# A change to a kernel

A Trainium2 kernel in raw Bass. Each change is traced through the code before it is run; then its result is given, and at the end why.

## The inputs

From the reference program:

~~~python
D_MODEL = 1024
BATCH = 1
SEQ = 256
DEPTH = 2
HEAD_DIM = 64
HG_HEADS = 4
HG_WIDTH = HG_HEADS * HEAD_DIM
HG_CHUNK = 64
ATT_HEADS = 8
ATT_KV_HEADS = 2
ATT_WIDTH = ATT_HEADS * HEAD_DIM
ATT_KV_WIDTH = ATT_KV_HEADS * HEAD_DIM
WINDOW = 128
ROPE_THETA = 10000.0
SG_GROUPS = 4
SG_WIDTH = SG_GROUPS * HEAD_DIM
SG_CHUNK = 128
MIX_WIDTH = HG_WIDTH + ATT_WIDTH + SG_WIDTH
IN_SPLITS = (HG_WIDTH, HG_WIDTH, HG_WIDTH, HG_WIDTH,
             ATT_WIDTH, ATT_KV_WIDTH, ATT_KV_WIDTH,
             SG_WIDTH, SG_WIDTH)
IN_WIDTH = sum(IN_SPLITS)
D_FF = 2816
PLE_DIM = 256
N_NORMS = 8
EPS = 1e-6
MASK_VALUE = -1e30
LB_FLOOR = 1e-30
N_META = 16
N_A_LAYERS = DEPTH // 2
N_B_LAYERS = DEPTH - N_A_LAYERS
CONV_W = 3
N_HEADS = 8
QK_NOPE_DIM = 128
QK_ROPE_DIM = 64
V_DIM = 128
Q_RANK = 384
KV_RANK = 256
Q_BLOCK = 128
N_GROUPS = 8
EXPERTS_PER_GROUP = 8
N_EXPERTS = N_GROUPS * EXPERTS_PER_GROUP
TOP_K_IN_GROUP = 2
D_EXPERT = 256
EXPERT_BLOCK = 128
NORM_EPS = 1e-6
def setup_inputs(seed=0):
    out = dict(first_inputs(seed))
    for name, value in second_inputs(seed + 1).items():
        if name != "x":
            out[name + "_2"] = value
    return out
def setup_inputs(seed=0):
    import zlib
    import numpy as np
    out = dict(_drawn_inputs(seed))
    spreads = {}
    factors = {'attn_sinks': 4.041,
     'norm_mix_g_2': 3.59,
     'norm_ffn_g_2': 3.805,
     'kv_norm_g_2': 8.0,
     'ckv_norm_g_2': 8.0,
     'cq_norm_g_2': 8.0,
     'final_norm_g_2': 2.827}
    for name, (base, spread) in spreads.items():
        noise = np.random.default_rng([zlib.crc32(name.encode()), seed]).standard_normal(out[name].shape)
        drawn = base * np.exp(spread * noise) if base else spread * noise
        out[name] = __import__('jax').numpy.asarray(drawn.astype(out[name].dtype))
    for name, factor in factors.items():
        out[name] = (out[name] * factor).astype(out[name].dtype)
    return out
~~~

## The kernel

This version passes the check below. Parts that the changes do not touch are left out, as marked.

~~~python
from contextlib import ExitStack
import numpy as np
import concourse.bass as bass
from concourse import mybir
F32 = mybir.dt.float32
I32 = mybir.dt.int32
ALU = mybir.AluOpType
ACT = mybir.ActivationFunctionType
AX = mybir.AxisListType
P = 128
D = 1024
KD = D // P
SEQ = 256
DEPTH = 2
META = 16
T2 = META + SEQ
EPS = 1e-6
SLOTS = 4
UNIT = 6144
PART = UNIT // 3
# ... lines 21 to 26 left out
NE = 64
BLK = 32
TOPK = 2
GROUP = SLOTS
MAX_BLOCKS = NE + (T2 * TOPK) // BLK
MAX_GROUPS = -(-MAX_BLOCKS // GROUP)
# ... lines 33 to 36 left out
NH2 = 8
# ... lines 38 to 43 left out
def const_table():
    p = np.arange(P)[:, None].astype(np.float64)
    c = np.arange(P)[None, :].astype(np.float64)
    parts, at, n = [], {}, 0
# ... lines 48 to 50 left out
        at[name] = (n, a.shape[1])
# ... lines 52 to 61 left out
    first, parts, first_n, n = parts, [], n, 0
# ... lines 63 to 83 left out
NCONST = CONSTS.shape[1]
NCONST2 = CONSTS2.shape[1]
# ... lines 86 to 88 left out
         "hgrn_lb_logits"]
def expert_parts(gate, up, down):
    layers, experts = gate.shape[:2]
# ... lines 92 to 98 stand in the diff
def by_partition(w, k):
    return np.ascontiguousarray(w.reshape(k, P, -1).transpose(1, 0, 2).reshape(P, -1))
def mla_parts(dkv, dq, ukv, uq):
    rope = dkv[:, KV_RANK:]
    down = np.concatenate([dkv[:, :KV_RANK], rope, rope], 1)
    heads = uq.reshape(Q_RANK, NH2, P + ROPE2)
    up = np.concatenate([x.reshape(Q_RANK, -1) for x in (heads[:, :, :P], heads[:, :, P:])], 1)
    return by_partition(down, KD), by_partition(dq, KD), by_partition(ukv, 2), by_partition(up, 3)
# ... lines 107 to 111 left out
def row_starts(shapes):
    at, n = {}, 0
    for name in ROWS2:
        at[name] = n
        n += int(np.prod(shapes[name])) // P
    return at, n
ARENA = 16128
LEVELS_AT = CONST_AT["levels"][0]
assert CONST_AT["upto"][0] == LEVELS_AT - 512
class Semaphores:
    def __init__(self, sem):
# ... lines 123 to 145 left out
        self.pe_step = sem("pe_step")
# ... lines 147 to 220 left out
        self.mla_scores = sem("mla_scores")
        self.mla_probs = sem("mla_probs")
        self.mla_probs_turned = sem("mla_probs_turned")
        self.mla_probsT = sem("mla_probsT")
        self.mla_pv = sem("mla_pv")
        self.mla_lat_copied = sem("mla_lat_copied")
        self.mla_masked = sem("mla_masked")
class MoeSemaphores:
    def __init__(self, sem):
        self.onehot_ready = sem("onehot_ready")
        self.selected = sem("selected")
        self.xgT_ready = sem("xgT_ready")
        self.hid_turned = sem("hid_turned")
        self.hidT_ready = sem("hidT_ready")
        self.silu = sem("silu")
        self.hidden = sem("hidden")
        self.y_copied = sem("y_copied")
        self.weights_ready = sem("weights_ready")
        self.dn_loaded = sem("dn_loaded")
        self.dn_used = sem("dn_used")
        self.combined = sem("combined")
        self.added = sem("added")
def build(nc, A, out):
    ctx = ExitStack()
    with ctx:
        def sb(name, shape, dt=F32):
            return ctx.enter_context(nc.sbuf_tensor(name, shape, dt))
        S = Semaphores(lambda name: ctx.enter_context(nc.semaphore(name)))
        S_mla = [ctx.enter_context(nc.semaphore(f"mla_loaded{i}")) for i in range(5)]
        unit_loaded = [ctx.enter_context(nc.semaphore(f"unit_loaded{i}")) for i in range(SLOTS)]
        unit_free = [ctx.enter_context(nc.semaphore(f"unit_free{i}")) for i in range(SLOTS)]
        ring = sb("ring", [P, SLOTS, UNIT])
        h = sb("h", [P, 3, D])
        xn = sb("xn", [P, 3, D])
        xT = sb("xT", [P, KD, T2])
        const = sb("const", [P, NCONST])
        mixed_rows = sb("mixed_rows", [P, 1088])
# ... lines 258 to 261 left out
        arena = sb("arena", [P, ARENA])
        PS = ctx.enter_context(nc.psum_tensor("PS", [P, 8, 512], F32))
        rowsf = rows[:, :, :].rearrange("p a b -> p (a b)")
# ... lines 265 to 294 left out
        sgw = sb("sgw", [P, 4, P])
# ... lines 296 to 343 left out
        def xcol(t):
            return slice(META + P * t, META + P * (t + 1)) if t < 2 else slice(0, META)
# ... lines 346 to 398 left out
        def slot_w(slot, k, w):
            return ring[:, slot, 0:k * w].rearrange("p (k w) -> p k w", k=k)
# ... lines 401 to 427 left out
        def cols(name, n, first=0):
            return gT2[:, G2[name] + first:G2[name] + first + n]
        def several(name, n):
            return [[ctx.enter_context(nc.semaphore(f"moe{i}_{name}{j}")) for j in range(n)] for i in range(DEPTH)]
        slot_free = [ctx.enter_context(nc.semaphore(f"slot_free{j}")) for j in range(SLOTS)]
        gu_loaded, gu_used = several("gu_loaded", 2), several("gu_used", 2)
        HALF = KD // 2
        LAST_BANK = (6, 0, 2)
        M = [MoeSemaphores(lambda name: ctx.enter_context(nc.semaphore(f"moe{i}_{name}"))) for i in range(DEPTH)]
# ... lines 437 to 471 left out
        sl = arena[:, 4080:4336]
        hid2 = arena[:, 11456:11712]
        hidT = take(5936, [2, P])
        ysb = arena[:, 6704:7728]
        weightsT = arena[:, 7728:7728 + T2]
        weights_, weights1 = take(8000, [3, P]), take(8400, [3, P])
# ... lines 478 to 508 stand in the diff
            table = {}
            for i in range(DEPTH):
# ... lines 511 to 519 stand in the diff
        rope_rows_ = take(0, [2, T2])
        rsb, ksb, qsb = [arena[:, 544 + T2 * i:544 + T2 * (i + 1)] for i in range(3)]
        latsq = take(1360, [5, T2])
        ropetmp = take(2720, [2, 2, T2])
        ckvT = take(3808, [2, T2])
        cqT = take(4352, [3, T2])
        krT = arena[:, 5296:5296 + T2]
        qrT = take(5568, [NH2 // 2, T2])
# ... lines 528 to 530 left out
        prob = [take(at, [2, T2]) for at in (10064, 10608, 11152, 0)]
        probT = [take(at, [2, 3, P]) for at in (544, 1312, 2720, 3488)]
        eps_ms = small[:, 192:195]
        STEPS = [(t, p) for t in range(2) for p in range(4)]
        NS = len(STEPS)
        Q = slice(META, T2)
        PROBS0, OUT0, PAIR0 = 2 * DEPTH, 2 * DEPTH, 3 * DEPTH
        def bank_set(s):
# ... lines 539 to 559 stand in the diff
                for i in range(pieces):
# ... lines 561 to 586 stand in the diff
            pe.wait_ge(S.mla_normed, n)
            for t in range(tiles):
                r = META if t == 2 else P
                last = nc.tensor.matmul(PS[:, 7, xcol(t)], lhsT=cst("ones")[0:r, :], rhs=diagm[0:r, t, 0:r], start=True, stop=True)
            last.then_inc(S.mla_turned, 1)
        def mla_sums(pe, first, n, tiles=3):
            pe.wait_ge(S.mla_lat_copied, first + n)
            for t in range(tiles):
                r = META if t == 2 else P
                for m in range(n):
                    last = nc.tensor.matmul(PS[0:r, 7, 500 + t:501 + t], lhsT=latsq[:, first + m, xcol(t)],
                                            rhs=cst("ones")[:, 0:1], start=m == 0, stop=m == n - 1)
            last.then_inc(S.mla_turned, 1)
        def mla_pe(pe):
            mm = nc.tensor.matmul
            for n in range(2):
# ... lines 603 to 612 stand in the diff
                last.then_inc(S.mla_down_done, 1)
            pe.wait_ge(S_mla[0], 16 * MLA_LOADS[0])
            pe.wait_ge(S.h2T_vec, H2T_VEC[2] + 5)
            for m in range(3):
                down(dkv, xT2, m, m)
# ... lines 618 to 620 left out
            pe.wait_ge(S_mla[1], 16 * MLA_LOADS[1])
# ... lines 622 to 635 left out
            pe.wait_ge(S_mla[2], 16 * MLA_LOADS[2])
# ... lines 637 to 644 left out
            for t in range(3):
                w = META if t == 2 else P
                for hf in range(2):
                    b = bank_of()
                    for k in range(2):
                        last = mm(PS[0:w, b, :], lhsT=ckvT[:, k, xcol(t)], rhs=ukv[:, k, 4 * hf:4 * hf + 4, P:2 * P],
# ... lines 651 to 653 left out
            pe.wait_ge(S_mla[3], 16 * (HALVES_LOADS[0] + MLA_LOADS[3]))
            pe.drain().then_inc(slot_free[2], 1)
            def q_rope(pair):
# ... lines 657 to 670 stand in the diff
                q_head(2 * pair)
                q_head(2 * pair + 1)
            def scores(s):
# ... lines 674 to 689 left out
                last.then_inc(S.mla_scores, 1)
            def probs_turn(s):
# ... lines 692 to 697 left out
                last.then_inc(S.mla_probs_turned, 1)
            def outputs(s):
                (t, p), b = STEPS[s], bank_set(s)
                pe.wait_ge(S.mla_probsT, s + 1)
                pieces = keys(t)[1]
                for i in range(2):
                    hd = 2 * p + i
                    for n_, c in enumerate(pieces):
                        ck = META if c == 2 else P
                        last = mm(PS[:, b, i * P:(i + 1) * P], lhsT=val[0:ck, c, hd * P:(hd + 1) * P],
                                  rhs=probT[s % 4][0:ck, i, c, :], start=n_ == 0, stop=n_ == len(pieces) - 1)
                last.then_inc(S.mla_pv, 1)
            def projected(t, n, pair):
                pe.wait_ge(S.attT_ready, OUT0 + STEPS.index((t, pair)) + 1)
                if pair == 0:
                    if t == 0:
                        pe.wait_ge(S_mla[4], 16 * MLA_LOADS[4])
                        pe.wait_ge(S.mla_roped, NH2 // 2)
# ... lines 716 to 722 stand in the diff
            queries(1)
            scores(0)
            queries(2)
# ... lines 726 to 731 left out
            pe.drain().then_inc(slot_free[3], 1)
# ... lines 733 to 755 left out
            pe.drain().then_inc(slot_free[0], 1)
            projected(1, 1, 3)
            pe.drain().then_inc(slot_free[1], 1)
# ... lines 759 to 761 left out
        def mla_act(act):
            a_ = nc.scalar
            act.dma_start(rope_rows_, A["mla_rope"].rearrange("p (a b) -> p a b", a=2)).then_inc(S.const2_loaded, 16)
# ... lines 765 to 778 left out
            def copy(dst, w, cols_):
# ... lines 780 to 782 left out
                a_.activation(dst, PS[0:w, bank, cols_], ACT.Copy).then_inc(S.mla_copied, 1)
# ... lines 784 to 830 left out
        def mla_vec(dve):
# ... lines 832 to 883 left out
            def roped(pair):
                dve.wait_ge(S.qk_turned, PAIR0 + pair + 1)
# ... lines 886 to 888 left out
                v_.tensor_tensor(qrT[:, pair, Q], tmp[:, 0, Q], tmp[:, 1, Q], ALU.add).then_inc(S.mla_roped, 1)
            scale = (P + ROPE2) ** -0.5
            def masked(s):
                (t, p), b, c = STEPS[s], bank_set(s), 2 * (s % 4)
                dve.wait_ge(S.mla_scores, s + 1)
# ... lines 894 to 926 left out
        def second_weights(sp, load):
# ... lines 928 to 936 left out
            for a, b in ((2, 5), (5, 8)):
                sp.dma_start(conv_out_b[:, a - 2:b - 2], w[:, a:b, 512:1024]).then_inc(S.final_loaded, 16)
            groups = experts(sp, 0)
# ... lines 940 to 1022 stand in the diff
            def fetched(g, in_halves):
                es = [sp.value_load(eid[0:1, bass.ds(g * GROUP + j, 1)], min_val=0, max_val=NE - 1) for j in range(GROUP)]
# ... lines 1025 to 1042 stand in the diff
        def second_pool(pool, rstd, power):
            for r in range(28, 34):
                rstd(r, 3)
# ... lines 1046 to 1200 left out
        def moe_act(act, i, r):
# ... lines 1202 to 1223 left out
            def group(g):
                act.wait_ge(gu_used[i][1], g * GROUP + GROUP)
                act.wait_ge(M[i].hidden, g + 1)
                a_.activation(sl, PS[:, 2, 0:DE], ACT.Silu).then_inc(M[i].silu, 1)
                act.wait_ge(M[i].hid_turned, g + 1)
                a_.activation(weightsT[:, 0:width], PS[:, 4, 0:width], ACT.Copy)
                a_.activation(hidT, PS[:, 3, 0:2 * P].rearrange("p (f c) -> p f c", f=2), ACT.Copy).then_inc(M[i].hidT_ready, 1)
                for n in range(2):
                    act.wait_ge(M[i].dn_used, g * 2 * GROUP + GROUP * (n + 1))
                    a_.activation(ysb[:, 512 * n:512 * n + 512], PS[:, 4 + n, :], ACT.Copy).then_inc(M[i].y_copied, 1)
# ... lines 1234 to 1280 left out
        def moe_vec(dve, i, r):
# ... lines 1282 to 1451 left out
            final = dve.value_load(ng_last[0:1, 0:1], min_val=NE // GROUP - 1, max_val=MAX_GROUPS - 1)
            def group(g, is_last):
                dve.wait_ge(M[i].y_copied, 2 * g + 2)
                weights()
                settle()
                if is_last:
                    add_outputs(g, (0, 1))
                else:
                    selection()
                dve.wait_ge(M[i].silu, g + 1)
                v_.tensor_tensor(hid2, sl, PS[:, 2, DE:2 * DE], ALU.mult).then_inc(M[i].hidden, 1)
                if not is_last:
                    add_outputs(g)
                elif nt == 3:
                    add_outputs(g, (2,))
                if not is_last:
                    gathered(g + 1)
# ... lines 1469 to 1471 left out
            for c in range(2):
                for t in range(nt):
                    dve.wait_ge(M[i].combined, nt * groups + nt * c + t + 1)
                    w = META if t == 2 else P
                    part = h[0:w, t, 512 * c:512 * c + 512]
# ... lines 1477 to 1479 left out
        def second_pe(pe, loaded, dense):
# ... lines 1481 to 1487 left out
            for x in range(KD):
# ... lines 1489 to 1505 left out
                if j == 1:
                    pe.drain().then_inc(slot_free[slot], 1)
# ... lines 1508 to 1515 left out
        def dense_rows(src, w, bank, t, width, kk, at=0):
# ... lines 1517 to 1521 left out
        def moe_pe(pe, i):
# ... lines 1523 to 1535 left out
            last.then_inc(S.pe_step, 1)
# ... lines 1537 to 1539 left out
            last.then_inc(S.pe_step, 1)
            warm(3)
            def select(n, ks, first=False):
                if ks[0] == 0 and not first:
                    pe.wait_ge(M[i].onehot_ready, nt - 1 + n)
                for k in ks:
                    for t in range(nt):
# ... lines 1547 to 1549 left out
                        bank, at = (7 * (k // 2), k % 2) if first else (k // HALF, k % HALF)
# ... lines 1551 to 1557 left out
            def combine(n, t, bank=6, adds=None):
                w = META if t == 2 else P
                if bank == 6:
                    pe.wait_ge(M[i].added, nt * n + (t if adds is None else adds) + 1)
# ... lines 1562 to 1567 left out
            def hidden_turn(g):
                pe.wait_ge(M[i].hidden, g + 2)
                for f in range(2):
                    last = nc.tensor.transpose(PS[:, 3, f * P:(f + 1) * P], hid2[:, f * P:(f + 1) * P], ident)
                pe.wait_ge(M[i].weights_ready, g + 1)
                for t in range(nt):
# ... lines 1574 to 1606 stand in the diff
                                last.then_inc(M[i].dn_used, 1)
            def first_group():
                gate_up(0, 0, 0)
                select(1, HIGH[:1])
                pe.wait_ge(S.vec_step, 4 * i + 4)
                mm(PS[:, 7, 0:32], lhsT=cst("ones")[0:NE, :], rhs=cmpe[0:NE, :], start=True, stop=True).then_inc(S.pe_step, 1)
                select(1, HIGH[1:])
                gate_up(0, 1, 0)
                select(2, LOW)
                hidden_turn(0)
# ... lines 1617 to 1623 stand in the diff
                    combine(g, 2, 6, 1)
# ... lines 1625 to 1647 stand in the diff
                def weighted(c, tiles):
                    for t in tiles:
# ... lines 1650 to 1660 stand in the diff
            pe.sem_inc(M[i].combined, nt)
            first_group()
            for g in range(1, WRITTEN[i]):
                written_out(g)
# ... lines 1665 to 1675 stand in the diff
            sp.dma_start(const[:, 0:CONST_FIRST], A["const_table"][:, 0:CONST_FIRST]).then_inc(S.const_loaded, 16)
            sp.dma_start(gT1[:, :], A["norm_gains"].rearrange("l n (k c) -> (l n k) c", c=P)).then_inc(S.const_loaded, 16)
            sp.dma_start(h[:, 0:2, :], x_in).then_inc(S.h_loaded, 16)
            def load(use, slot, parts):
                assert len(parts) == 3
                sp.wait_ge(unit_free[slot], use + 1)
                for dst, src in parts:
                    sp.dma_start(dst, src).then_inc(unit_loaded[slot], 16)
            def load_first(parts, signals):
                for (dst, src), signal in zip(parts, signals):
                    sp.dma_start(dst, src).then_inc(signal, 16)
            def kparts(slot, w, c0, n, splits=(0, 3, 6, 8)):
                dst = slot_w(slot, KD, n)
                src = w.rearrange("o (k p) f -> p (o k) f", p=P)
# ... lines 1690 to 1698 left out
            def ffn(l, u0, gu, down):
                gu, down = A[gu][bass.ds(l, 1)], A[down][bass.ds(l, 1)]
                first = l == u0 == 0
# ... lines 1702 to 1731 left out
            for t in range(2):
                sp.wait_ge(S.out_ready, t + 1)
                sp.dma_start(out.rearrange("o (t p) d -> p (o t) d", p=P)[:, t:t + 1, :], xn[:, t:t + 1, :]).then_inc(S.out_stored, 16)
            sp.wait_ge(S.out_stored, 32)
        @block.gpsimd
        def _(pool):
# ... lines 1738 to 1742 left out
            def power(n, dst, src, count):
                pool.wait_ge(S.ms_ready, n + 1)
                nc_.tensor_tensor(dst, src, cst("minus_half")[:, 0:count], ALU.pow).then_inc(S.rstd_ready, 1)
            for l in range(DEPTH):
                pool.wait_ge(S.h_upd, 4 * l + 1)
                pool.sem_inc(S.pad, 1)
                n0 = POWS * l
                power(n0, rsh, msh, 2)
                for i in range(4):
                    nc_.dma_start(rows[:, i, :], A["norm_gains"][bass.ds(l, 1), 2 * i + 1, :].to_broadcast([P, D])).then_inc(S.rows_loaded, 16)
                nc_.dma_start(sgw[:, :, :], A["sg_spatial_w"][bass.ds(l, 1)].rearrange("o g t s -> t (o g) s")).then_inc(S.rows_loaded, 16)
                with nc.allow_non_contiguous_dma(reason="512 words"):
                    nc_.dma_start(sgb[:, :], A["sg_spatial_b"][bass.ds(l, 1)].rearrange("o g t -> t (o g)")).then_inc(S.rows_loaded, 16)
# ... lines 1756 to 1774 left out
        def _(act):
# ... lines 1776 to 1940 left out
            for name in ROWS2:
# ... lines 1942 to 1944 left out
                src = ap.rearrange(f"{dims} (k c) -> ({dims} k) c", c=P) if dims else ap.rearrange("(k c) -> k c", c=P)
# ... lines 1946 to 1963 left out
        def _(dve):
# ... lines 1965 to 1973 left out
            def post(l, i, n0, factor, src, made=None):
                b = 4 * l + i
                def half(v, u):
# ... lines 1977 to 2113 left out
            def ffn_post(l, i, n0, m):
                b = 4 * l + i
                def half(v, u):
# ... lines 2117 to 2159 left out
            def mixer(l):
# ... lines 2161 to 2214 left out
                def rotated(n, ts, c0, heads, place):
# ... lines 2216 to 2219 left out
                    size = nt * heads * 32
# ... lines 2221 to 2231 left out
                def place_q(t):
                    def place(e, a, b, op):
# ... lines 2234 to 2327 left out
            def ple(l):
# ... lines 2329 to 2331 left out
                def half(u):
# ... lines 2333 to 2371 left out
        def _(pe):
# ... lines 2373 to 2391 left out
            def loaded(use, slot):
# ... lines 2393 to 2472 left out
                def down(d, p):
                    bank, a, b = down_operands(d)[p]
                    return mm(PS[:, bank, :], lhsT=a, rhs=b, start=d == 0, stop=d == FF_UNITS - 1, skip_group_check=True)
# ... lines 2476 to 2542 left out
            def mixer(l):
                QF, AKV, AQ, HH, SU = range(U_IN, U_IN + 5)
                def arrived(u):
                    loaded(USES * l + u // SLOTS, u % SLOTS)
# ... lines 2547 to 2573 left out
                def level(i):
# ... lines 2575 to 2579 left out
                    for hd in range(4):
# ... lines 2581 to 2583 left out
                        qs = lev[rows_, i % 2, c, :] if i < 8 else qT[rows_, c, :]
# ... lines 2585 to 2603 left out
                def scores(i):
# ... lines 2605 to 2609 left out
                    qs = slice(0, P) if i == 0 else slice(P, 2 * P)
                    for n in range(8 if i == 0 else 4):
                        g, j = (n % 2, n // 2) if i == 0 else (i - 1, n)
                        r = slice(64 * g, 64 * g + 64)
                        at = 4 * g + j if i == 0 else j
# ... lines 2615 to 2695 left out
                def mixed(t, n, ks):
                    wo = slot_w((U_OUT + n) % SLOTS, KD, 512)
# ... lines 2698 to 2798 left out
~~~

## The check

Each version is built for the chip and then run in the instruction-level simulator with its race detector on. The run must end, and the outputs must be finite and agree with the reference within bounds. A version can fail by a data race, a semaphore race, a deadlock, NaN or inf, wrong values, a read of memory that it has not written, or a refusal by the build. The simulator fills memory that was never written with NaN and refuses most reads of bytes that still belong to an earlier tile. The race detector takes semaphore waits and drains, with what follows from them, as order. Queue order serves between TensorE's matmuls and transposes, except in the row-tile case below; on another engine it does not order a compute instruction's write after an earlier compute instruction's read, whatever the distance. It also counts as data races, when nothing orders them, two engines on one PSUM bank and 32-partition quadrant, reads included; two matmuls from different row tiles of one tiling mode into one bank and quadrant; and two Pool instructions in which different Q7 cores both read or both write the same 16 partitions, the cores being counted from each operand's start partition. A wait on an engine's compute instruction covers its earlier compute instructions. Most reads of SBUF or PSUM bytes last written under another tensor's name are refused, padding included.

## Change 1, to the kernel above

~~~diff
--- before.py
+++ after.py
@@ -92,7 +92,7 @@
     gu = np.stack([w.reshape(layers, experts, P, 2, 4, 256) for w in (gate, up)], 5)
     gu = gu.transpose(0, 1, 3, 2, 4, 5, 6).reshape(layers, experts, 2, P, PART)
     dn = down.reshape(layers, experts, 2, P, D).transpose(0, 1, 3, 2, 4).reshape(layers, experts, 1, P, PART)
-    return np.ascontiguousarray(np.concatenate([gu, dn], 2))
+    return np.ascontiguousarray(np.concatenate([gu, dn], 2).transpose(0, 2, 3, 1, 4))
 def w_out_rows(w):
     heads = w[:, 256:768].reshape(DEPTH, 2, 4, HD, D).transpose(0, 2, 1, 3, 4).reshape(DEPTH, 512, D)
     return np.ascontiguousarray(np.concatenate([w[:, 0:256], heads, w[:, 768:1024]], 1))
@@ -478,31 +478,52 @@
         wgt = {i: arena[:, 8864 + 4 * i:8867 + 4 * i] for i in range(2)}
         def chunks_of(v):
             return [v[:, 512 * q:512 * q + 512] for q in range(v.shape[1] // 512)]
-        RING = [[chunks_of(ring[:, j, PART * n:PART * (n + 1)]) for j in range(GROUP)] for n in range(3)]
-        AHEAD = [chunks_of(xT[:, :, :].rearrange("p k t -> p (k t)")[:, 0:PART]), chunks_of(rowsf[:, 1024:1024 + PART]),
-                 chunks_of(arena[:, 8896:8896 + PART]),
-                 chunks_of(const[:, LEVELS_AT:LEVELS_AT + 1024]) + [sgw[:, :, :].rearrange("p g t -> p (g t)"), arena[:, 10944:11456]]]
-        SPARE = [chunks_of(mixed_rows[:, 0:1024]) + [const[:, LEVELS_AT - 512:LEVELS_AT], rowsf[:, 3072:3584]],
-                 [rowsf[:, 3584:4096], arena[:, 0:512], arena[:, 5424:5936], arena[:, 6192:6704]],
-                 chunks_of(h[:, 2, :]) + chunks_of(xn[:, 2, :])]
-        MORE = [chunks_of(arena[:, 11712:11712 + PART]), chunks_of(arena[:, 13760:15296]) + [arena[:, 15552:16064]]]
-        ROUTING = chunks_of(arena[:, 576:576 + PART])
-        CYCLE = [RING[0] + RING[1] + RING[2] + [MORE[0], AHEAD[3]] + SPARE[3 - i:] + SPARE[:2]
-                 + [AHEAD[1], AHEAD[2], MORE[1], AHEAD[0], ROUTING] for i in (0, 1)]
-        WRITTEN = (7, 5)
-        UNITS = 3 * GROUP
+        ringf = ring[:, :, :].rearrange("p s w -> p (s w)")
+        def ring_parts(n, j0, j1):
+            return ringf[:, (GROUP * n + j0) * PART:(GROUP * n + j1) * PART]
+        class Place:
+            def __init__(self, *pieces):
+                self.pieces = pieces
+                self.chunks = [c for v in pieces for c in chunks_of(v)]
+                assert len(self.chunks) == PART // 512
+            def first(self, x):
+                return 512 * sum(len(chunks_of(v)) for v in self.pieces[:x])
+        RING = [[Place(ring_parts(n, j, j + 1)) for j in range(GROUP)] for n in range(3)]
+        WHOLE = [Place(arena[:, 11712:11712 + PART]), Place(rowsf[:, 1024:1024 + PART]), Place(arena[:, 8896:8896 + PART]),
+                 Place(xT[:, :, :].rearrange("p k t -> p (k t)")[:, 0:PART])]
+        BITS = [Place(const[:, LEVELS_AT:LEVELS_AT + 1024], sgw[:, :, :].rearrange("p g t -> p (g t)"), arena[:, 10944:11456]),
+                Place(mixed_rows[:, 0:1024], const[:, LEVELS_AT - 512:LEVELS_AT], rowsf[:, 3072:3584]),
+                Place(rowsf[:, 3584:4096], arena[:, 0:512], arena[:, 5424:5936], arena[:, 6192:6704]),
+                Place(arena[:, 13760:15296], arena[:, 15552:16064])]
+        META_ROWS = Place(h[:, 2, :], xn[:, 2, :])
+        ROUTING = Place(arena[:, 576:576 + PART])
+        ALONE = [[ROUTING], [META_ROWS, ROUTING]]
+        WRITTEN = (7, 3)
+        STATIC = NE // GROUP - 2
+        def quad(i, g, n):
+            q = 3 * g + n
+            if g >= WRITTEN[i] or q < 3:
+                return RING[n]
+            if q < 5:
+                return (WHOLE, BITS)[q - 3]
+            return (RING + [WHOLE])[(q - 5) % 4]
         def home(i, g, n, j):
-            if g < WRITTEN[i]:
-                return CYCLE[i][(UNITS * g + GROUP * n + j) % len(CYCLE[i])]
-            return RING[n][j]
-        def in_one_piece(space):
-            return any(space is v for kind in RING for v in kind) or any(space is v for v in AHEAD[:3] + MORE[:1])
+            if (g, n) == (1, 2) and j < len(ALONE[i]):
+                return ALONE[i][j]
+            return quad(i, g, n)[j]
         def signal_of(i, g, n):
             if g == 1:
                 return (S.first_ahead_loaded, S.second_ahead_loaded, unit_loaded[0])[n]
             if g % 2 == 0 and 0 < g < WRITTEN[i]:
                 return unit_loaded[n + 1]
             return (gu_loaded[i][0], gu_loaded[i][1], M[i].dn_loaded)[n]
+        def loads_of(i, g, n):
+            if g == 0:
+                return 2
+            if (g, n) == (1, 2):
+                return 1 + sum(len(v.pieces) for v in ALONE[i])
+            v = quad(i, g, n)
+            return 1 if v in RING else sum(len(u.pieces) for u in v)
         def landed_tables():
             at = {id(unit_loaded[x]): counted(16, x) for x in range(SLOTS)}
             at.update({id(S.first_ahead_loaded): 16, id(S.second_ahead_loaded): 16})
@@ -511,9 +532,9 @@
                 for g in range(WRITTEN[i]):
                     for n in range(3):
                         sem = id(signal_of(i, g, n))
-                        at[sem] = at.get(sem, 0) + 16 * sum(1 if in_one_piece(home(i, g, n, j)) else 4 for j in range(GROUP))
+                        at[sem] = at.get(sem, 0) + 16 * loads_of(i, g, n)
                         table[i, g, n] = at[sem]
-            ahead = [[at[id((gu_loaded[i][0], gu_loaded[i][1], M[i].dn_loaded)[n])] + 16 * GROUP * (1 - WRITTEN[i]) for n in range(3)]
+            ahead = [[at[id((gu_loaded[i][0], gu_loaded[i][1], M[i].dn_loaded)[n])] + 16 * (1 - WRITTEN[i]) for n in range(3)]
                      for i in range(DEPTH)]
             return table, ahead
         LANDED, SURPLUS = landed_tables()
@@ -539,21 +560,18 @@
             return 2 * (s % 2 if s < 4 else (s - 2) % 3)
         def keys(t):
             return {0: (META + P, [0, 2]), 1: (T2, [0, 1, 2])}[t]
-        def first_load(sp, i, space, qs=None):
-            at = next(k for k, v in enumerate(CYCLE[i]) if v is space)
-            g, n, j = at // UNITS, at % UNITS // GROUP, at % GROUP
-            src, landed = A["expert_parts"][i][GROUP * g + j, n], signal_of(i, g, n)
-            if qs is None and space is AHEAD[0]:
-                sp.dma_start(xT[:, :, :].rearrange("p k t -> p (k t)")[:, 0:PART], src).then_inc(landed, 16)
-            elif qs is None and space is AHEAD[1]:
-                sp.dma_start(rowsf[:, 1024:1024 + PART], src).then_inc(landed, 16)
-            elif qs is None and space is AHEAD[2]:
-                sp.dma_start(arena[:, 8896:8896 + PART], src).then_inc(landed, 16)
-            elif qs is None and space is MORE[0]:
-                sp.dma_start(arena[:, 11712:11712 + PART], src).then_inc(landed, 16)
-            else:
-                for q in range(4) if qs is None else qs:
-                    sp.dma_start(space[q], src[:, 512 * q:512 * (q + 1)]).then_inc(landed, 16)
+        def parts_of(i, n, e, count):
+            return A["expert_parts"][i, n][:, bass.ds(e, count), :].rearrange("p e w -> p (e w)")
+        def ring_load(sp, i, g, n, j0=0, j1=GROUP):
+            loaded = signal_of(i, g, n)
+            place = RING.index(quad(i, g, n))
+            return sp.dma_start(ring_parts(place, j0, j1), parts_of(i, n, g * GROUP + j0, j1 - j0)).then_inc(loaded, 16)
+        def place_load(sp, i, g, n, j, xs=None):
+            place = home(i, g, n, j)
+            src, loaded = parts_of(i, n, g * GROUP + j, 1), signal_of(i, g, n)
+            for x in range(len(place.pieces)) if xs is None else xs:
+                at, v = place.first(x), place.pieces[x]
+                sp.dma_start(v, src[:, at:at + v.shape[1]]).then_inc(loaded, 16)
         def mla_weights(sp, groups):
             def load(n, dst, src, pieces):
                 w = src.shape[1] // pieces
@@ -561,26 +579,28 @@
                     sp.dma_start(dst[:, w * i:w * (i + 1)], src[:, w * i:w * (i + 1)]).then_inc(S_mla[n], 16)
             for half in range(2):
                 sp.wait_ge(gu_used[0][half], groups * GROUP)
-            load(0, ring[:, 0, 0:3072], A["mla_dkv"], 2)
-            load(1, ring[:, 1, 0:3072], A["mla_dq"], 2)
-            load(2, ring[:, 2, 0:4096], A["mla_ukv"], 2)
+            load(0, ringf[:, 8192:8192 + 3072], A["mla_dkv"], 2)
+            load(1, ringf[:, 12288:12288 + 3072], A["mla_dq"], 2)
+            load(2, ringf[:, 0:4096], A["mla_ukv"], 2)
+            load(3, ringf[:, 4096:4096 + 3072], A["mla_uq"][:, 0:3072], 2)
             sp.wait_ge(M[0].dn_used, groups * 2 * GROUP)
-            load(3, ring[:, 3, 0:4608], A["mla_uq"], 3)
-            for j in range(GROUP - 1):
-                sp.dma_start(ring[:, j, 2 * PART:3 * PART], A["expert_parts"][1][j, 2]).then_inc(M[1].dn_loaded, 16)
-            first_load(sp, 1, MORE[0])
-            first_load(sp, 1, MORE[1], range(3))
-            first_load(sp, 1, AHEAD[3], range(3))
-            first_load(sp, 1, SPARE[0], range(3))
-            first_load(sp, 1, SPARE[1], range(1))
+            load(3, ring_parts(2, 3, 4)[:, 0:1536], A["mla_uq"][:, 3072:4608], 1)
+            ring_load(sp, 1, 0, 2, 0, 3)
+            place_load(sp, 1, 1, 0, 0)
+            place_load(sp, 1, 1, 1, 3, (0,))
+            place_load(sp, 1, 1, 1, 0, (0, 1))
+            place_load(sp, 1, 1, 1, 1, (0, 1))
+            place_load(sp, 1, 1, 1, 2, (0,))
             sp.wait_ge(S.h2_sq, 3)
             sp.wait_ge(S.h2_turned, H2_TURNED[2] + 5)
-            first_load(sp, 1, SPARE[2])
+            place_load(sp, 1, 1, 2, 0)
             sp.wait_ge(S.mla_down_done, 6)
             wo = A["w_o_2"][0].rearrange("(k p) f -> p k f", p=P)
             for n in range(2):
                 for a in (0, 4):
-                    sp.dma_start(slot_w(n, KD, 512)[:, a:a + 4], wo[:, a:a + 4, 512 * n:512 * (n + 1)]).then_inc(S_mla[4], 16)
+                    sp.dma_start(w_o_half(n)[:, a:a + 4], wo[:, a:a + 4, 512 * n:512 * (n + 1)]).then_inc(S_mla[4], 16)
+        def w_o_half(n):
+            return ringf[:, 8192 + 4096 * n:8192 + 4096 * (n + 1)].rearrange("p (k w) -> p k w", k=KD)
         MLA_LOADS = [2, 2, 2, 3, 4]
         HALVES_LOADS = [GROUP, 2 * GROUP + MLA_LOADS[3]]
         def mla_spread(pe, n, tiles=3):
@@ -603,10 +623,10 @@
                 for t in range(2):
                     h2_turn(2, t, n, 4 + 2 * t + n, 2 * n + t + 1)
             h2_turn(2, 2, 0, 3, 5)
-            dkv = ring[:, 0, 0:3072].rearrange("p (k f) -> p k f", k=KD)
-            dq = ring[:, 1, 0:3072].rearrange("p (k f) -> p k f", k=KD)
-            ukv = ring[:, 2, 0:4096].rearrange("p (k h f) -> p k h f", k=2, h=NH2)
-            uq = ring[:, 3, 0:4608].rearrange("p (k f) -> p k f", k=3)
+            dkv = ringf[:, 8192:8192 + 3072].rearrange("p (k f) -> p k f", k=KD)
+            dq = ringf[:, 12288:12288 + 3072].rearrange("p (k f) -> p k f", k=KD)
+            ukv = ringf[:, 0:4096].rearrange("p (k h f) -> p k h f", k=2, h=NH2)
+            uq = [ringf[:, 4096:5632], ringf[:, 5632:7168], ring_parts(2, 3, 4)[:, 0:1536]]
             def down(w, src, m, bank, c=slice(0, T2)):
                 for k in range(KD):
                     last = mm(PS[:, bank, c], lhsT=w[:, k, m * P:(m + 1) * P], rhs=src[:, k, c], start=k == 0, stop=k == KD - 1)
@@ -657,14 +677,14 @@
                 if pair >= 2:
                     pe.wait_ge(S.mla_roped, pair - 1)
                 for k in range(3):
-                    last = mm(PS[:, 6 + pair % 2, Q], lhsT=uq[:, k, D + pair * P:D + (pair + 1) * P], rhs=cqT[:, k, Q],
+                    last = mm(PS[:, 6 + pair % 2, Q], lhsT=uq[k][:, D + pair * P:D + (pair + 1) * P], rhs=cqT[:, k, Q],
                               start=k == 0, stop=k == 2)
                 last.then_inc(S.qk_turned, 1)
             def q_head(hd):
                 if hd >= 2:
                     pe.wait_ge(S.mla_copied, KV_ITEMS + hd - 1)
                 for k in range(3):
-                    last = mm(PS[:, 4 + hd % 2, Q], lhsT=uq[:, k, hd * P:(hd + 1) * P], rhs=cqT[:, k, Q], start=k == 0, stop=k == 2)
+                    last = mm(PS[:, 4 + hd % 2, Q], lhsT=uq[k][:, hd * P:(hd + 1) * P], rhs=cqT[:, k, Q], start=k == 0, stop=k == 2)
                 last.then_inc(S.mla_products, 1)
             def queries(pair):
                 q_rope(pair)
@@ -716,7 +736,7 @@
                     else:
                         pe.wait_ge(S.h2_half, H2_HALF[3] + n + 1)
                 for k in (2 * pair, 2 * pair + 1):
-                    last = mm(PS[:, 6 + n, :], lhsT=xT[:, k, xcol(t)], rhs=slot_w(n, KD, 512)[:, k, :], start=k == 0, stop=k == KD - 1)
+                    last = mm(PS[:, 6 + n, :], lhsT=xT[:, k, xcol(t)], rhs=w_o_half(n)[:, k, :], start=k == 0, stop=k == KD - 1)
                 if pair == 3:
                     last.then_inc(S.out_done, 1)
             queries(0)
@@ -940,83 +960,75 @@
             mla_weights(sp, groups)
             experts(sp, 1)
         def experts(sp, i):
-            def part(e, j, n):
-                src = A["expert_parts"][i][e]
-                return sp.dma_start(ring[:, j, PART * n:PART * (n + 1)], src[:, n].rearrange("o p w -> p (o w)"))
-            def gate_up(e, j, half):
-                part(e, j, half).then_inc(gu_loaded[i][half], 16)
-            def down(e, j):
-                part(e, j, 2).then_inc(M[i].dn_loaded, 16)
-            def whole(g, n, j, loaded):
-                dst = {id(RING[a][c]): ring[:, c, PART * a:PART * (a + 1)] for a in range(3) for c in range(GROUP)}
-                dst.update({id(AHEAD[0]): xT[:, :, :].rearrange("p k t -> p (k t)")[:, 0:PART],
-                            id(AHEAD[1]): rowsf[:, 1024:1024 + PART], id(AHEAD[2]): arena[:, 8896:8896 + PART],
-                            id(MORE[0]): arena[:, 11712:11712 + PART]})
-                space, src = home(i, g, n, j), A["expert_parts"][i][GROUP * g + j, n]
-                if id(space) in dst:
-                    sp.dma_start(dst[id(space)], src).then_inc(loaded, 16)
-                else:
-                    for q in range(4):
-                        sp.dma_start(space[q], src[:, 512 * q:512 * (q + 1)]).then_inc(loaded, 16)
             if i == 0:
-                first_load(sp, 0, MORE[0])
-                first_load(sp, 0, MORE[1], range(3))
-                first_load(sp, 0, AHEAD[3], range(3))
-                first_load(sp, 0, SPARE[0], range(3))
-            for pair in ((0, 1), (2, 3)) if i == 0 else ((2, 3), (0, 1)):
-                if i and pair == (0, 1):
-                    sp.wait_ge(S.mla_scores, NS)
-                    first_load(sp, 1, AHEAD[1])
-                    first_load(sp, 1, SPARE[0], range(3, 4))
-                    first_load(sp, 1, SPARE[1], range(2, 3))
-                    sp.wait_ge(S.mla_probs_turned, NS)
-                    first_load(sp, 1, SPARE[1], range(1, 2))
-                    first_load(sp, 1, AHEAD[3], range(3, 4))
-                    sp.wait_ge(S.mla_pv, NS)
-                    first_load(sp, 1, SPARE[1], range(3, 4))
-                    first_load(sp, 1, AHEAD[2])
-                for j in pair:
-                    sp.wait_ge(slot_free[j], i + 1)
-                    gate_up(slice(j, j + 1), j, 0)
-                for j in pair:
-                    gate_up(slice(j, j + 1), j, 1)
-                for j in pair:
-                    if i == 0 or j == GROUP - 1:
-                        down(slice(j, j + 1), j)
-            sp.wait_ge(S.pe_step, 4 * i + 1)
-            if i == 0:
-                first_load(sp, 0, AHEAD[1])
-                first_load(sp, 0, AHEAD[2])
-                first_load(sp, 0, AHEAD[3], range(3, 4))
-                first_load(sp, 0, SPARE[0], range(3, 4))
-                first_load(sp, 0, SPARE[1])
-            first_load(sp, i, MORE[1], range(3, 4))
-            first_load(sp, i, AHEAD[0])
-            def part_used(at):
-                g, n = at // UNITS, at % UNITS // GROUP
+                place_load(sp, 0, 1, 0, 0)
+                place_load(sp, 0, 1, 1, 3, (0,))
+                place_load(sp, 0, 1, 1, 0, (0, 1))
+                place_load(sp, 0, 1, 1, 1, (0, 1))
+                sp.wait_ge(slot_free[0], 1)
+                ring_load(sp, 0, 0, 0, 0, 3)
+                sp.wait_ge(slot_free[1], 1)
+                ring_load(sp, 0, 0, 0, 3, 4)
+                ring_load(sp, 0, 0, 1, 0, 2)
+                sp.wait_ge(slot_free[2], 1)
+                ring_load(sp, 0, 0, 1, 2, 4)
+                ring_load(sp, 0, 0, 2, 0, 1)
+                sp.wait_ge(slot_free[3], 1)
+                ring_load(sp, 0, 0, 2, 1, 4)
+                sp.wait_ge(S.pe_step, 1)
+                place_load(sp, 0, 1, 0, 1)
+                place_load(sp, 0, 1, 0, 2)
+                place_load(sp, 0, 1, 1, 0, (2,))
+                place_load(sp, 0, 1, 1, 1, (2,))
+                place_load(sp, 0, 1, 1, 2)
+            else:
+                sp.wait_ge(slot_free[2], 2)
+                ring_load(sp, 1, 0, 0, 0, 2)
+                sp.wait_ge(slot_free[3], 2)
+                ring_load(sp, 1, 0, 0, 2, 4)
+                ring_load(sp, 1, 0, 2, 3, 4)
+                sp.wait_ge(S.mla_scores, NS)
+                place_load(sp, 1, 1, 0, 1)
+                place_load(sp, 1, 1, 1, 1, (2,))
+                place_load(sp, 1, 1, 1, 2, (2,))
+                sp.wait_ge(S.mla_probs_turned, NS)
+                place_load(sp, 1, 1, 1, 2, (1,))
+                place_load(sp, 1, 1, 1, 0, (2,))
+                sp.wait_ge(S.mla_pv, NS)
+                place_load(sp, 1, 1, 1, 2, (3,))
+                place_load(sp, 1, 1, 0, 2)
+                sp.wait_ge(slot_free[0], 2)
+                ring_load(sp, 1, 0, 1, 0, 2)
+                sp.wait_ge(slot_free[1], 2)
+                ring_load(sp, 1, 0, 1, 2, 4)
+                sp.wait_ge(S.pe_step, 5)
+            place_load(sp, i, 1, 1, 3, (1,))
+            place_load(sp, i, 1, 0, 3)
+            def part_used(g, n):
                 if n < 2:
                     sp.wait_ge(gu_used[i][n], GROUP * (g + 1))
                 else:
                     sp.wait_ge(M[i].dn_used, 2 * GROUP * (g + 1))
-            size = len(CYCLE[i])
-            for at in range(size, UNITS * WRITTEN[i]):
-                if at == size or (at - size) % GROUP == 0:
-                    part_used(at - size)
-                g, n, j = at // UNITS, at % UNITS // GROUP, at % GROUP
-                whole(g, n, j, signal_of(i, g, n))
-                if at == size + GROUP - 1:
+            for q in range(5, 3 * WRITTEN[i] + 3):
+                g, n = q // 3, q % 3
+                before = max(p for p in range(q) if quad(i, p // 3, p % 3) is quad(i, g, n))
+                part_used(before // 3, before % 3)
+                if q == 5:
+                    ring_load(sp, i, 1, 2, len(ALONE[i]), GROUP)
                     sp.wait_ge(S.routed, i + 1)
-                    first_load(sp, i, ROUTING)
-            for n in range(3):
-                for j in range(GROUP):
-                    last = max(at for at in range(UNITS * WRITTEN[i]) if at % size == GROUP * n + j)
-                    if j == 0 or last % GROUP == 0:
-                        part_used(last)
-                    e = WRITTEN[i] * GROUP + j
+                    place_load(sp, i, 1, 2, len(ALONE[i]) - 1)
+                elif quad(i, g, n) is WHOLE:
+                    for j in range(GROUP):
+                        place_load(sp, i, g, n, j)
+                else:
+                    ring_load(sp, i, g, n)
+            with sp.Fori(WRITTEN[i] + 1, STATIC) as g:
+                for n, loaded in enumerate((gu_loaded[i][0], gu_loaded[i][1], M[i].dn_loaded)):
                     if n < 2:
-                        gate_up(slice(e, e + 1), j, n)
+                        sp.wait_ge(gu_used[i][n], g * GROUP)
                     else:
-                        down(slice(e, e + 1), j)
+                        sp.wait_ge(M[i].dn_used, g * 2 * GROUP)
+                    sp.dma_start(ring_parts(n, 0, GROUP), parts_of(i, n, g * GROUP, GROUP)).then_inc(loaded, 16)
             sp.wait_ge(S.routed, i + 1)
             groups = sp.value_load(ng[0:1, 0:1], min_val=NE // GROUP, max_val=MAX_GROUPS)
             final = sp.value_load(ng_last[0:1, 0:1], min_val=NE // GROUP - 1, max_val=MAX_GROUPS - 1)
@@ -1025,18 +1037,18 @@
                 for half in range(2):
                     sp.wait_ge(gu_used[i][half], g * GROUP)
                     for j in range(GROUP):
-                        gate_up(bass.ds(es[j], 1), j, half)
+                        sp.dma_start(ring_parts(half, j, j + 1), parts_of(i, half, es[j], 1)).then_inc(gu_loaded[i][half], 16)
                 sp.wait_ge(M[i].dn_used, g * 2 * GROUP)
                 if not in_halves:
                     for j in range(GROUP):
-                        down(bass.ds(es[j], 1), j)
+                        sp.dma_start(ring_parts(2, j, j + 1), parts_of(i, 2, es[j], 1)).then_inc(M[i].dn_loaded, 16)
                     return
                 for n, loaded in ((0, M[i].dn_loaded), (1, S_mla[3])):
                     for j in range(GROUP):
-                        to = ring[:, j, 4096:6144].rearrange("p (f n) -> p f n", f=2)
-                        from_ = A["expert_parts"][i][bass.ds(es[j], 1)][:, 2].rearrange("o p (f n) -> p (o f) n", f=2)
+                        to = ring_parts(2, j, j + 1).rearrange("p (f n) -> p f n", f=2)
+                        from_ = parts_of(i, 2, es[j], 1).rearrange("p (f n) -> p f n", f=2)
                         sp.dma_start(to[:, :, 512 * n:512 * n + 512], from_[:, :, 512 * n:512 * n + 512]).then_inc(loaded, 16)
-            with sp.Fori(WRITTEN[i] + 1, final) as g:
+            with sp.Fori(STATIC, final) as g:
                 fetched(g, False)
             fetched(final, True)
             return groups
@@ -1574,33 +1586,37 @@
                     w = META if t == 2 else P
                     last = nc.tensor.transpose(PS[:, 4, P * t:P * t + w], weights_[0:w, t, :], ident[0:w, 0:w])
                 last.then_inc(M[i].hid_turned, 1)
-            def arrived(g, n, static):
+            def arrived(g, n, static, listed):
                 if static is not None:
                     pe.wait_ge(signal_of(i, static, n), LANDED[i, static, n])
                     return
-                pe.wait_ge((gu_loaded[i][0], gu_loaded[i][1], M[i].dn_loaded)[n], g * 64 + max(SURPLUS[i][n], 0))
-            def gate_up(g, half, static=None):
+                loaded = (gu_loaded[i][0], gu_loaded[i][1], M[i].dn_loaded)[n]
+                if listed:
+                    pe.wait_ge(loaded, g * 64)
+                else:
+                    pe.wait_ge(loaded, g * 16 + max(SURPLUS[i][n], 0))
+            def gate_up(g, half, static=None, listed=False):
                 pe.wait_ge(M[i].xgT_ready, 1 if static == half == 0 else 2 * g + half + 2)
-                arrived(g, half, static)
+                arrived(g, half, static, listed)
                 for k in (LOW, HIGH)[half]:
                     if static == 0 and k == HALF // 2:
                         pe.wait_ge(M[i].xgT_ready, 2)
                     for j in range(GROUP):
-                        w = RING[half][j] if static is None else home(i, static, half, j)
+                        w = (RING[half][j] if static is None else home(i, static, half, j)).chunks
                         last = mm(PS[BLK * j:BLK * (j + 1), 2, :], lhsT=xgT[:, k, j * BLK:(j + 1) * BLK],
                                   rhs=w[k % HALF], start=k == 0, stop=k == KD - 1)
                         if k % HALF == HALF - 1:
                             last.then_inc(gu_used[i][half], 1)
-            def down(g, static=None, ns=range(2), is_last=False):
+            def down(g, static=None, ns=range(2), is_last=False, listed=False):
                 if ns[0] == 0:
                     pe.wait_ge(M[i].hidT_ready, g + 1)
-                    arrived(g, 2, static)
+                    arrived(g, 2, static, listed)
                 for n in ns:
                     if is_last and n:
                         pe.wait_ge(S_mla[3], 16 * HALVES_LOADS[i])
                     for f in range(2):
                         for j in range(GROUP):
-                            w = RING[2][j] if static is None else home(i, static, 2, j)
+                            w = (RING[2][j] if static is None else home(i, static, 2, j)).chunks
                             last = mm(PS[BLK * j:BLK * (j + 1), 4 + n, :], lhsT=hidT[:, f, j * BLK:(j + 1) * BLK],
                                       rhs=w[2 * f + n], start=f == 0, stop=f == 1)
                             if f == 1:
@@ -1617,7 +1633,7 @@
                 select(2, HIGH[:1])
                 down(0, 0)
                 select(2, HIGH[1:])
-            def rest(g, static=None):
+            def rest(g, static=None, listed=False):
                 combine(g, 0)
                 combine(g, 1, 0)
                 if nt == 3:
@@ -1625,23 +1641,23 @@
                 hidden_turn(g)
                 pe.wait_ge(M[i].added, nt * g + 3)
                 select(g + 2, LOW[:1])
-                down(g, static)
+                down(g, static, listed=listed)
                 select(g + 2, LOW[1:])
                 select(g + 2, HIGH)
             def written_out(g):
                 gate_up(g, 0, g)
                 gate_up(g, 1, g)
                 rest(g, g)
-            def group(g):
-                gate_up(g, 0)
-                gate_up(g, 1)
-                rest(g)
+            def group(g, listed):
+                gate_up(g, 0, listed=listed)
+                gate_up(g, 1, listed=listed)
+                rest(g, listed=listed)
             def last_group(g):
-                gate_up(g, 0)
+                gate_up(g, 0, listed=True)
                 combine(g, 0)
                 pe.wait_ge(M[i].xgT_ready, 2 * g + 3)
                 combine(g, 1, 0)
-                gate_up(g, 1)
+                gate_up(g, 1, listed=True)
                 if nt == 3:
                     combine(g, 2, 6, 1)
                 hidden_turn(g)
@@ -1650,11 +1666,11 @@
                         w = META if t == 2 else P
                         mm(PS[0:w, LAST_BANK[t] + c, :], lhsT=weightsT[:, P * t:P * t + w], rhs=ysb[:, c * 512:(c + 1) * 512],
                            start=True, stop=True).then_inc(M[i].combined, 1)
-                down(g, ns=(0,), is_last=True)
+                down(g, ns=(0,), is_last=True, listed=True)
                 pe.wait_ge(M[i].added, nt * g + nt + 1)
                 pe.wait_ge(M[i].y_copied, 2 * g + 3)
                 weighted(0, range(nt - 1))
-                down(g, ns=(1,), is_last=True)
+                down(g, ns=(1,), is_last=True, listed=True)
                 weighted(0, (nt - 1,))
                 pe.wait_ge(M[i].y_copied, 2 * g + 4)
                 weighted(1, range(nt))
@@ -1665,11 +1681,15 @@
             for n in range(3):
                 if SURPLUS[i][n] < 0:
                     pe.sem_inc((gu_loaded[i][0], gu_loaded[i][1], M[i].dn_loaded)[n], -SURPLUS[i][n])
+            with pe.Fori(WRITTEN[i], STATIC) as g:
+                group(g, False)
+            for n in range(3):
+                pe.sem_inc((gu_loaded[i][0], gu_loaded[i][1], M[i].dn_loaded)[n], (64 - 16) * (STATIC - 1) - max(SURPLUS[i][n], 0))
             pe.wait_ge(S.routed, i + 1)
             groups = pe.value_load(ng[0:1, 0:1], min_val=NE // GROUP, max_val=MAX_GROUPS)
             final = pe.value_load(ng_last[0:1, 0:1], min_val=NE // GROUP - 1, max_val=MAX_GROUPS - 1)
-            with pe.Fori(WRITTEN[i], final) as g:
-                group(g)
+            with pe.Fori(STATIC, final) as g:
+                group(g, True)
             last_group(final)
         @block.sync
         def _(sp):
~~~

### Trace

1. The diff in order.
   - `expert_parts`: host axes become layer, part, partition, expert, word.
   - Places: `ringf`, `ring_parts`, `Place`, `quad`, `home`, `loads_of`, `WRITTEN=(7,3)`, `STATIC=14`; these cover ring, arena, xT, rows, mixed_rows, const, sgw, h and xn.
   - `landed_tables`: counts loads per quad; `SURPLUS` uses 16 per group.
   - `parts_of`, `ring_load`, `place_load` replace `first_load`.
   - `mla_weights`: dkv, dq, ukv, uq and w_o move in the ring; two of three uq pieces precede the `dn_used` wait. Semaphores `S_mla[0..4]`.
   - `mla_pe`, `projected`: operands follow the moves.
   - `experts`, `fetched`: new load order, a static loop and a listed loop.
   - `moe_pe`: `.chunks`, the `listed` flag, two loops with `sem_inc` between.

2. Host layout and shapes. The concatenation is (layers, 64, 3, 128, 2048), so `.transpose(0, 2, 3, 1, 4)` gives (layers, 3, 128, 64, 2048). `A["expert_parts"][i, n][:, bass.ds(e, count), :]` is [128, count, 2048], flattened to count*2048 words. `ring_parts(n, j0, j1)` has the same width, and 12*2048 = 24576 = 4*6144. Sizes and expert order agree.

3. Does the first group of layer 0 overwrite a slot not yet freed? Slot s holds parts 3s to 3s+2. After `slot_free[0]` parts 0-2 are loaded; after `[1]` parts 3, 4, 5; after `[2]` parts 6, 7, 8; after `[3]` parts 9, 10, 11. Every range lies inside the freed slot. Each n gets two DMAs, matching `if g == 0: return 2`.

4. Is any quad reloaded before its reader finishes? Layer 0: q=5 takes RING[0] from j=1, the earlier use being q=0, and `part_used(0, 0)` waits for 4. q=8 takes WHOLE, whose earlier use is q=3, so the wait is `gu_used` at 8. The last, q=23, takes RING[2] after q=19, that is g=6, n=1. Layer 1 ends at q=11: 9 follows 5, 10 follows 6, 11 follows 7. For the static loop, g=8 waits `gu_used` at 32, which covers groups 0 to 7. The reuse waits hold.

5. Do the load counts reach the PE waits? `gu_loaded[0][0]` receives 32 at g=0, 16 at g=3 (q=9, RING[0]) and 16 at g=5 (q=15, RING[2]), total 64. `SURPLUS` is 64 + 16*(1-7) = -32, so PE adds 32 to reach 96; group 7 adds 16 and waits `g * 16` = 112. Group 13 waits 208. The later `sem_inc` adds 48*13 = 624, giving 832, and group 14 adds four DMAs of 16, giving 896 = 14*64. For layer 1 the surplus is 32 - 32 = 0; g=3 waits 48 = 32 + 16. These counts balance.

6. Could the g=7 load fill the count awaited for g=5 on one semaphore? q=21 waits for q=17, the down stage of g=5, so PE has already passed the gate wait of g=5. q=22 waits on q=18 in group 6. The ordering closes it.

7. MLA destinations. dkv is 8192..11264 and dq 12288..15360, both in RING[1]; ukv is 0..4096 and uq's first two pieces 4096..7168, all in RING[0]. All are released by the two waits `sp.wait_ge(gu_used[0][half], groups * GROUP)`. The third uq piece is at 22528..24064, in RING[2], after `dn_used`. The new list `uq = [...]` matches each 1536-word piece. So no destination is overwritten early; data placement is sound here.

8. What else counts on `S_mla[3]`? The last listed group loads its second down halves with `for n, loaded in ((0, M[i].dn_loaded), (1, S_mla[3]))`: four DMAs, 64 in all for layer 0. PE, inside `down(g, ns=(1,), is_last=True, listed=True)`, waits `pe.wait_ge(S_mla[3], 16 * HALVES_LOADS[i])`, and `HALVES_LOADS[0]` is 4, so 64.
   Before the change, `load(3, ...)` followed `sp.wait_ge(M[0].dn_used, groups * 2 * GROUP)`. `dn_used` reaches that total only after the last `down` with n=1, which is after PE passes its wait for 64. All three uq increments were therefore ordered behind that wait.
   After the change, `load(3, ringf[:, 4096:4096 + 3072], A["mla_uq"][:, 0:3072], 2)` is above it. Is anything else holding it back?

9. SP order after `fetched(final, True)`: the two `gu_used` waits, loads 0, 1, 2, two pieces of load 3, then the `dn_used` wait. `gu_used[0][1]` reaches groups*4 when `gate_up(final, 1)` completes in `last_group`. On PE come afterwards the hidden turn, `down` with n=0, the `added` and `y_copied` waits, `weighted(0, ...)`, and only then the wait for 64. SP waits for none of these, nor for the half loads to land.
   Thus four half-load DMAs and two uq DMAs, 96 in all, may be outstanding on `S_mla[3]` when PE awaits 64. Two uq pieces plus two halves meet it, as do partial increments of all six. The Trainium skill's DMA page says that two DMAs in flight on one semaphore can satisfy a wait before the earlier one has landed, and that DMAs on one queue are not ordered in completion. Issue order on SP does not close this.

10. Does the first half's wait order the second halves? `down` with n=0 waits `M[0].dn_loaded`, a different semaphore with different DMAs. It says nothing about the four second-half DMAs. The ambiguity stands on every pass through layer 0, because SP issues these loads regardless of the input values.

11. Layer 1 releases. `slot_free[2]`, after the key and value products, frees 0..4096, filled by `ring_load(sp, 1, 0, 0, 0, 2)`. `slot_free[3]` frees uq: parts 2, 3 and 11, as loaded. `slot_free[0]` and `[1]` free the w_o halves 8192..12288 and 12288..16384, taken by RING[1] pairs. w_o itself lands after `sp.wait_ge(S.mla_down_done, 6)`, when dkv and dq are consumed. The total on `S_mla[3]` for layer 1, 11 DMAs, still agrees.

12. Weighing. Layout, reuse and counts are consistent, and nothing printed points to a build refusal or a cycle. The fault is the early uq load: the layer-0 wait for 64 on `S_mla[3]` can be met by increments of different DMAs. A resulting stale read of the down weights would be a consequence of the same ambiguity, so the semaphore itself is the expected first report. The forecast is a semaphore race at the last expert group of layer 0.

Verdict before the run: it fails with a semaphore race (chance of passing: 6 in 100).

### Result

The version failed with a semaphore race.

~~~text
SemaphoreRace: PE (I-10395) waits for semaphore $208 mla_loaded3 >= 64, which can be met by SP (I-731) (incremented it to 16), SP (I-736) (incremented it to 32), SP (I-741) (incremented it to 48), SP (I-746) (incremented it to 64) and also by SP (I-741) (incremented it to 48), SP (I-746) (incremented it to 64), SP (I-757) (incremented it to 80), SP (I-758) (incremented it to 96): on hardware the wait may pass after either.
~~~

## Trying a fix

Steps 8 and 9 found it: SP I-731 to I-746 are the four second halves, I-757 and I-758 the two early uq pieces, both groups reaching PE's 64 on `mla_loaded3`. The early pieces need another semaphore; `S_mla[2]` is already awaited before uq is read.

~~~diff
--- before.py
+++ after.py
@@ -583,5 +583,5 @@
             load(1, ringf[:, 12288:12288 + 3072], A["mla_dq"], 2)
             load(2, ringf[:, 0:4096], A["mla_ukv"], 2)
-            load(3, ringf[:, 4096:4096 + 3072], A["mla_uq"][:, 0:3072], 2)
+            load(2, ringf[:, 4096:4096 + 3072], A["mla_uq"][:, 0:3072], 2)
             sp.wait_ge(M[0].dn_used, groups * 2 * GROUP)
             load(3, ring_parts(2, 3, 4)[:, 0:1536], A["mla_uq"][:, 3072:4608], 1)
@@ -602,5 +602,5 @@
         def w_o_half(n):
             return ringf[:, 8192 + 4096 * n:8192 + 4096 * (n + 1)].rearrange("p (k w) -> p k w", k=KD)
-        MLA_LOADS = [2, 2, 2, 3, 4]
+        MLA_LOADS = [2, 2, 4, 1, 4]
         HALVES_LOADS = [GROUP, 2 * GROUP + MLA_LOADS[3]]
         def mla_spread(pe, n, tiles=3):
~~~

PE's wait on `S_mla[2]` becomes 64, the total of its four loads. On `S_mla[3]` the only uq piece left follows the `dn_used` wait, hence PE's wait for 64; later waits become 80 and 144, matching 4+1 and 4+1+4 loads. The early loads stay early. The remaining risk is a left-out line with a fixed count, or a second fault in the reworked expert loads; their printed counts balance. Chance of passing: 85 in 100.

The patched version passed the check.

The run confirms that the early uq loads on `S_mla[3]` were the fault; the patched version was not run on a chip. The patch cures it: their separate semaphore leaves the loads early. PE's wait before the ukv products now also covers those pieces, and counts all four loads on `S_mla[2]`. "both groups reaching PE's 64" is loose to the point of error: the uq pieces alone add 32, and the other 32 must come from the halves, in the message from two of them.

## Why change 1 failed

What decides the case is a rule that the message applies and the Trainium skill's DMA page states: two DMAs in flight on one semaphore can fill a wait before the earlier has landed. An increment that the wait does not count is harmless when it is ordered after the wait, or after the increments that the wait counts, and the `dn_used` wait gave all three uq pieces that order before the change. A chip could otherwise multiply by down weights not yet arrived (not run).

The trace in hindsight. Steps 8 and 9 decided it: the 64 counts awaited, the lost `dn_used` order, and the two kinds of load that share `S_mla[3]`.

Step 5 works through only `gu_loaded[0][0]` and layer 1's surplus and first wait. The other `gu_loaded` and `dn_loaded` counts agree when recounted: `gu_loaded[0][1]` totals 32 + 16 + 64 = 112, a surplus of 16, so PE waits 128 at group 7.

The patched version keeps the layout, places and reuse of steps 2 to 7 and 11. It moves two uq loads from `S_mla[3]` to `S_mla[2]`, so step 11's total of 11 DMAs becomes 9. It passes, which supports those closures in the simulator only.

To carry over. When a load is moved above a wait, list everything else that increments its semaphore and check whether the crossed wait was what ordered the load after an earlier wait on that semaphore, or after the increments which that wait counts, even where the destination buffer is already free.
